# A change to a kernel

A Trainium2 kernel in raw Bass. Each change is traced through the code before it is run; then its result is given, and at the end why.

## The inputs

From the reference program:

~~~python
D_MODEL = 1024
BATCH = 1
SEQ = 128
DEPTH = 2
DEC_BATCH = 1
DEC_SEQ = 128
PAST_LEN = 128
GRID_W = 64
HEAD_DIM = 64
ROPE_THETA = 10000.0
ROPE_FREQS = HEAD_DIM // 4
Q_BLOCK = 128
RMS_EPS = 1e-6
N_EVEN = (DEPTH + 1) // 2
N_ODD = DEPTH // 2
A_Q_HEADS = 8
A_KV_HEADS = 2
A_GROUP = A_Q_HEADS // A_KV_HEADS
B_HEADS = 4
B_V_DIM = 2 * HEAD_DIM
A_Q_W = A_Q_HEADS * HEAD_DIM
A_KV_W = A_KV_HEADS * HEAD_DIM
B_QK_W = B_HEADS * 2 * HEAD_DIM
B_V_W = B_HEADS * B_V_DIM
AB_IN = A_Q_W + 2 * A_KV_W + 2 * B_QK_W + B_V_W
AB_OUT = A_Q_W + B_V_W
AB_SPLITS = (A_Q_W, A_Q_W + A_KV_W, A_Q_W + 2 * A_KV_W, A_Q_W + 2 * A_KV_W + B_QK_W,
             A_Q_W + 2 * A_KV_W + 2 * B_QK_W)
C_HEADS = 16
C_WIDTH = C_HEADS * HEAD_DIM
NA_ROWS = 8
NA_COLS = 16
N_EXPERTS = 16
N_GROUPS = 4
EXPERTS_PER_GROUP = N_EXPERTS // N_GROUPS
TOP_K = 2
D_EXPERT = 1024
kernel_name = 'hybrid_diffusion_prefix_step'
F32 = jnp.float32
~~~

The reference program's inputs, by name, type and shape:

~~~text
x_prompt: float32 [1, 128, 1024]
x_sample: float32 [1, 128, 1024]
cache_a_k: float32 [1, 1, 128, 2, 64]
cache_a_v: float32 [1, 1, 128, 2, 64]
cache_b_k: float32 [1, 1, 128, 4, 2, 64]
cache_b_v: float32 [1, 1, 128, 4, 128]
cache_c_k: float32 [1, 1, 128, 16, 64]
cache_c_v: float32 [1, 1, 128, 16, 64]
c: float32 [1, 1024]
c_ctx: float32 [1024]
w_mod: float32 [2, 1024, 6144]
b_mod: float32 [2, 6144]
norm_mix: float32 [2, 1024]
norm_ffn: float32 [2, 1024]
w_in_ab: float32 [1, 1024, 2304]
w_out_ab: float32 [1, 1024, 1024]
a_q_norm: float32 [1, 64]
a_k_norm: float32 [1, 64]
b_q_norm: float32 [1, 64]
b_k_norm: float32 [1, 64]
lam_q1: float32 [1, 64]
lam_k1: float32 [1, 64]
lam_q2: float32 [1, 64]
lam_k2: float32 [1, 64]
b_subln: float32 [1, 128]
w_in_c: float32 [1, 1024, 3072]
w_out_c: float32 [1, 1024, 1024]
c_q_norm: float32 [1, 64]
c_k_norm: float32 [1, 64]
c_rpb: float32 [1, 16, 15, 31]
w_router: float32 [1024, 16]
b_router: float32 [16]
w_gate: float32 [2, 16, 1024, 1024]
w_up: float32 [2, 16, 1024, 1024]
w_down: float32 [2, 16, 1024, 1024]
~~~

## The kernel

This version passes the check below. Parts that the changes do not touch are left out, as marked.

~~~python
import numpy as np
import concourse.bass as bass
from concourse import mybir
from contextlib import ExitStack
F32 = mybir.dt.float32
I32 = mybir.dt.int32
ALU = mybir.AluOpType
ACT = mybir.ActivationFunctionType
AX = mybir.AxisListType
D = 1024
P = 128
DC = D // P
TT = 2
LAYERS = 2
HD = 64
GRID_W = 64
# ... lines 17 to 21 left out
NE, NG, EG = 16, 4, 4
NA_COLS = 16
LAM_INIT = 0.2
MASKED = -1.0e30
UC = 512
SLOTS = 6
# ... lines 28 to 30 left out
MOE_UNITS = 12
# ... lines 32 to 39 left out
def constants():
# ... lines 41 to 44 left out
    row, lane = np.arange(P)[:, None], np.arange(P)[None, :]
# ... lines 46 to 56 left out
    first = np.clip(col - NA_COLS // 2, 0, GRID_W - NA_COLS)
# ... lines 58 to 62 left out
    for half, pos in enumerate((np.arange(P) // GRID_W, np.arange(P) % GRID_W)):
# ... lines 64 to 112 left out
def psum_jobs():
# ... lines 114 to 139 left out
    def engine(name):
        kind = name[0]
        if kind == "hT":
            return ("act", "dve")[name[4]]
        if kind == "qkv":
            return ("act", "dve")[name[3]]
        if kind == "S":
            return "dve" if name[1:3] == (1, 1) else "act"
        return EMPTIED_BY[kind]
# ... lines 149 to 151 left out
def build(nc, a):
    ctx = ExitStack()
    with ctx:
        def sb(name, shape, dt=F32):
            return ctx.enter_context(nc.sbuf_tensor(name, shape, dt))
# ... lines 157 to 162 stand in the diff
        const = sb("const", [P, NCONST])
        gates = sb("gates", [P, D])
# ... lines 165 to 172 stand in the diff
        cond = sb("cond", [P, DC, 32])
        modc = sb("modc", [P, LAYERS, 4, TT, DC])
        gain = sb("gain", [P, 6, HD])
        subg = sb("subg", [P, P])
        lamv = sb("lamv", [P, 4, HD])
        lamw = sb("lamw", [P, 2, HD])
        lam = sb("lam", [P, 4])
        wr = sb("wr", [P, DC, NE])
# ... lines 181 to 202 left out
        bank = [ctx.enter_context(nc.psum_tensor(f"bank{i}", [P, 512], F32)) for i in range(8)]
        def K(name):
            at, n = CONST[name]
            return const[:, at:at + n]
        qkv = [work[:, 3072 * t:3072 * (t + 1)] for t in range(TT)]
        cache = work[:, 6144:8192]
        QT = work[:, 8192:9216].rearrange("p (c q) -> p c q", c=8)
        KT = work[:, 9216:11264].rearrange("p (c k) -> p c k", c=8)
# ... lines 211 to 216 stand in the diff
        def oT(l, t, c, n=1):
            at = 3072 * t + P * c + (2304 - 4 * P if l == 0 and c >= 4 else 0)
            return work[:, at:at + n * P]
        rot = hT[:, :, :].rearrange("p c n -> p (c n)")
        y = work[:, 0:2048].rearrange("p (t d) -> p t d", t=2)
        htok = work[:, 2048:4096].rearrange("p (t d) -> p t d", t=2)
        hgT = work[:, 4096:5120].rearrange("p (c s) -> p c s", c=8)
        yd = work[:, 5120:6144]
        sg = work[:, 8192:9216]
        hid = work[:, 9216:10240]
        hidT = work[:, 10240:11264].rearrange("p (c s) -> p c s", c=8)
        pick = work[:, 13312:13568].rearrange("p (t s) -> p t s", t=2)
        gpick = work[:, 13568:13824].rearrange("p (t s) -> p t s", t=2)
        GT = work[:, 13824:14080].rearrange("p (t q) -> p t q", t=2)
        filled = sem("bank_filled")
        emptied = {"act": sem("bank_emptied_act"), "dve": sem("bank_emptied_dve")}
        dense_ld = [sem(f"dense_loaded{i}") for i in range(SLOTS)]
        moe_used = [sem(f"moe_used{l}") for l in range(LAYERS)]
        moe_ld = [[sem(f"moe_loaded{l}_{i}") for i in range(SLOTS)] for l in range(LAYERS)]
        ld_const, ld_vec, ld_x, ld_gb, ld_small, ld_router = (
            sem(n) for n in ("ld_const", "ld_vec", "ld_x", "ld_gate_bias", "ld_small", "ld_router"))
        ld_cache = [sem(f"ld_cache{l}") for l in range(LAYERS)]
        ld_bias = sem("ld_bias")
        turns = sem("turns")
        out_kv = [sem(f"out_kv{l}") for l in range(LAYERS)]
# ... lines 242 to 247 left out
        ssq_ready, xn_ready, x_ready = sem("ssq_ready"), sem("xn_ready"), sem("x_ready")
        squares, normed = sem("squares"), sem("qk_normed")
        max_ready, exps_ready, shared, o_ready = (
            sem(n) for n in ("max_ready", "exps_ready", "probs_shared", "o_ready"))
        logit_max, mask_ready, rounds_ready = (sem(n) for n in ("logit_max", "mask_ready", "rounds_ready"))
# ... lines 253 to 259 stand in the diff
            powers["norm", l, 0, 0], powers["norm", l, 0, 1] = ss[:, 0:1], ss[:, 1:2]
            powers["qk", l, 0], powers["qk", l, 1] = hss[:, 0:n], hss[:, 32:32 + n]
            if l == 0:
                powers["sub", 0, 0], powers["sub", 0, 1] = hss[:, 0:4], hss[:, 0:4]
            powers["norm", l, 1, 0], powers["norm", l, 1, 1] = ss[:, 0:1], ss[:, 1:2]
# ... lines 265 to 280 left out
        MOE_AT = [N0 % SLOTS, len(units) % SLOTS]
        def fill(name):
            return number[name] + 1
        def read_at(g):
            kind, l, u = units[g]
            return fill({"mod": ("mod", l, u), "in": ("qkv", l, u, 1), "out": ("wo", l, u, 1)}[kind])
        def emptied_by(name):
            return emptied[engine_of[name]], done_at[name]
        def exps_done(l, t, b):
            return (exps_ready, b + 1) if (l, t) == (1, 1) else emptied_by(("S", l, t, b, 1))
        def bank_of(name):
            return bank[number[name] % 8]
        w_in = [a["w_in_ab"][0], a["w_in_c"][0]]
        w_out = [a["w_out_ab"][0], a["w_out_c"][0]]
        def unit_cols(u):
            kind, l, i = u
            return min(UC, QKV_COLS[l] - i * UC) if kind == "in" else UC
# ... lines 298 to 304 stand in the diff
            def dense(layer, rounds_of_0=None):
                for i, u in enumerate(dense_units(layer)):
                    g = N0 * layer + i
                    if layer == 1 and i < SLOTS:
                        sp.wait_ge(moe_used[0], rounds_of_0 * (PAIRS * MOE_UNITS) + (i + 1))
                    elif g >= SLOTS:
                        sp.wait_ge(filled, read_at(g - SLOTS))
# ... lines 312 to 326 stand in the diff
                        load(k, at[k % 2], n * MOE_UNITS + (k + 1))
                first, later = range(SLOTS), range(SLOTS, MOE_UNITS)
                for k in range(SLOTS):
                    sp.wait_ge(filled, read_at((N0 if l == 0 else len(units)) - SLOTS + k))
                    load(k, (k % 2) * D * D, None)
                sp.wait_ge(rounds_ready, l + 1)
                r_end = sp.value_load(rounds[0:1, 0:1], min_val=1, max_val=ROUNDS_MAX)
                with sp.Fori(0, r_end) as r:
                    with sp.Fori(0, PAIRS - 1) as i:
                        units_of(r * PAIRS + i, i, later)
                        units_of(r * PAIRS + i + 1, i + 1, first)
                    units_of(r * PAIRS + (PAIRS - 1), PAIRS - 1, later)
                    with sp.If(r + 1 < r_end):
                        units_of((r + 1) * PAIRS, 0, first)
# ... lines 341 to 351 stand in the diff
            r0 = experts(0)
            dense(1, r0)
            experts(1)
            for t, name in enumerate(("y_prompt", "y_sample")):
                sp.wait_ge(x_ready, 4 * 4 - 1 + t)
                sp.dma_start(a[name], x[:, t, :]).then_inc(out_y, 16)
            sp.wait_ge(out_y, 32)
        @block.gpsimd
        def _(pool):
# ... lines 361 to 363 left out
            for l in range(LAYERS):
                for kind in range(2):
                    k = 2 * l + kind
                    at = (2 + 3 * kind) * D
                    pool.dma_start(gates[32 * k + 2:32 * k + 3, :], a["b_mod"][l:l + 1, at:at + D]).then_inc(ld_gb, 16)
# ... lines 369 to 371 left out
            for i, name in enumerate(("lam_q1", "lam_k1", "lam_q2", "lam_k2")):
                pool.dma_start(lamv[:, i, :], a[name][0].partition_broadcast(P)).then_inc(ld_small, 16)
            at = 0
            for name in ("cache_a_k", "cache_a_v", "cache_b_k", "cache_b_v"):
                src = a[name][0, 0]
# ... lines 377 to 383 stand in the diff
                pool.wait_ge(power_asked, list(powers).index(which) + 1)
                pool.tensor_tensor(v, v, K("mhalf")[:, 0:v.shape[1]], ALU.pow).then_inc(power_taken, 1)
            pool.wait_ge(ld_const, 16)
            for l in range(LAYERS):
                power("norm", l, 0, 0)
                power("norm", l, 0, 1)
                last = -(-QKV_COLS[l] // UC) - 1
# ... lines 391 to 400 left out
                if l == 1:
                    pool.wait_ge(filled, fill(("qkv", 1, last, 1)))
                    rpb = a["c_rpb"]
                    for r in range(2):
                        for r2 in range(2):
                            src = bass.AP(rpb.tensor, rpb.offset + (r2 - r + 7) * 31 + 15 - 63, [[1, 64], [15 * 31, 16], [1, 64]])
                            pool.dma_start(bias[64 * r:64 * r + 64, :, 64 * r2:64 * r2 + 64], src).then_inc(ld_bias, 16)
                if l == 0:
                    power("sub", 0, 0)
                    power("sub", 0, 1)
                    pool.wait_ge(filled, fill(("O", 0, 1, BATCHES - 1)))
# ... lines 412 to 418 left out
        def _(pe):
            def bank_free(name):
                k = number[name]
                if k >= 8 and k not in after_loop:
                    pe.wait_ge(*emptied_by(jobs[k - 8][0]))
                return bank_of(name)
            def arrived(u):
                g = unit_no[u]
                pe.wait_ge(dense_ld[g % SLOTS], 16 * len([h for h in range(g + 1) if h % SLOTS == g % SLOTS]))
                return ring[g % SLOTS]
            def transposes(name, parts):
                b = bank_free(name)
                for i, src in enumerate(parts):
                    ins = pe.transpose(b[:, i * P:(i + 1) * P], src, K("ident"))
                ins.then_inc(filled, 1)
            def mod(l, u):
                w = arrived(("mod", l, u))
                b = bank_free(("mod", l, u))
                for c in range(DC):
                    j = 32 * (c % 4)
                    ins = pe.matmul(b[j:j + 32, :], cond[:, c, :], w[:, c, :], start=c < 4, stop=c >= 4,
                                    tile_position=(0, j))
                ins.then_inc(filled, 1)
            def add_groups(l, u):
                v, name = u // 2, mod_sum(l, u)
                b = bank_free(name)
                pe.wait_ge(*emptied_by(("mod", l, u)))
                if v in (2, 5):
                    k = 2 * l + v // 5
# ... lines 448 to 461 stand in the diff
                b = bank_free(("qkv", l, u, t))
                for h in range(2):
                    pe.wait_ge(*emptied_by(("hT", l, 0, t, h)))
                for c in range(DC):
                    ins = pe.matmul(b[:, 0:n], hT[:, c, t * P:(t + 1) * P], w[:, c, 0:n], start=c == 0, stop=c == DC - 1)
                ins.then_inc(filled, 1)
            def reverse_bias(i):
                pe.wait_ge(ld_bias, 64)
                pe.matmul(bank_free(("rev", i))[:, :], K("rev"), bias[:, 4 * i:4 * i + 4, :], start=True, stop=True).then_inc(filled, 1)
            def gate_rows(l, kind, u, t):
                name, k = ("gb", l, kind, u, t), 2 * l + kind
                b = bank_free(name)
                pe.wait_ge(ld_gb, 64)
                pe.wait_ge(*emptied_by([n for n, _ in jobs[:number[name]] if n[0] == "modG"][-1]))
                pe.matmul(b[:, :], K("selg")[:, 2 * k + t:2 * k + t + 1].to_broadcast([P, P]),
                          gates[:, u * UC:(u + 1) * UC], start=True, stop=True).then_inc(filled, 1)
            def out_project(l, u, t):
# ... lines 479 to 485 left out
                ins.then_inc(filled, 1)
# ... lines 487 to 491 left out
            def attention(l, t):
# ... lines 493 to 512 left out
                def scores(b):
                    banks = [bank_free(("S", l, t, b, e)) for e in range(2)]
                    for i in range(2):
                        for e in range(2):
                            h = 4 * b + 2 * i + e
                            kc = h // 2 if l == 1 else (h // 4 if h < 8 else 2 + (h - 8) // 2)
                            rows = slice(64 * e, 64 * e + 64)
                            ins = pe.matmul(banks[e][:, i * nk:(i + 1) * nk], QT[rows, h // 2, :], KT[rows, kc, 0:nk],
                                            start=True, stop=True, tile_position=(64 * e, 0))
                            if i == 1:
                                ins.then_inc(filled, 1)
                def values(b):
# ... lines 525 to 536 left out
                    if b == 0:
                        pe.wait_ge(*emptied_by(("qkv", l, -(-QKV_COLS[l] // UC) - 1, t)))
# ... lines 539 to 546 left out
                    elif l == 0:
                        for kc in range(1 + t):
                            for e in range(2):
                                ins = pe.matmul(ob[64 * e:64 * e + 64, 0:2 * P], keys(kc, 640 + HD * b, 128 + HD * b, HD),
                                                pt[:, 4 * kc + 2 * e:4 * kc + 2 * e + 2, :], start=kc == 0, stop=kc == t,
                                                tile_position=(0, 64 * e))
                    else:
                        for i in range(2):
                            for kc in range(1 + t):
                                for e in range(2):
                                    at = HD * (4 * b + 2 * i + e)
                                    ins = pe.matmul(ob[64 * e:64 * e + 64, i * P:(i + 1) * P], keys(kc, 2 * C_W + at, C_W + at, HD),
                                                    pt[:, 4 * kc + 2 * e + i, :], start=kc == 0, stop=kc == t,
                                                    tile_position=(0, 64 * e))
                    ins.then_inc(filled, 1)
# ... lines 562 to 572 left out
            def logits(l, t):
                for h in range(2):
                    pe.wait_ge(*emptied_by(("hT", l, 1, t, h)))
                pe.wait_ge(ld_router, 32)
                b = bank_free(("rt", l, t))
                for c in range(DC):
                    ins = pe.matmul(b[:, 0:NE], hT[:, c, t * P:(t + 1) * P], wr[:, c, :], start=c == 0, stop=c == DC - 1)
                ins.then_inc(filled, 1)
                for h in range(2):
                    transposes(("hk", l, t, h), [hT[:, 4 * h + i, t * P:(t + 1) * P] for i in range(4)])
            def router(l):
# ... lines 584 to 588 left out
                b = bank_free(("pos", l))
                pe.matmul(b[:, 0:16], K("upper"), chosen[:, 0, :], start=True, stop=True)
                pe.matmul(b[:, 16:32], K("upper"), chosen[:, 1, :], start=True, stop=False)
                pe.matmul(b[:, 16:32], K("ones"), chosen[:, 0, :], start=False, stop=True)
                pe.matmul(b[:, 32:48], K("ones"), chosen[:, 0, :], start=True, stop=False)
# ... lines 594 to 602 stand in the diff
                                ins = pe.matmul(bank[h][:, c * P:(c + 1) * P], htok[:, t, at:at + P], pick[:, t, :],
                                                start=t == 0, stop=t == 1)
                        ins.then_inc(m["gathered"], 1)
                def scatter(n):
                    for h in range(2):
                        pe.wait_ge(m[f"yd{h}_ready"], n + 1)
# ... lines 609 to 626 stand in the diff
                for t in range(TT):
# ... lines 628 to 667 stand in the diff
                add_groups(0, u)
            for l in range(LAYERS):
                for t in range(TT):
                    norm(l, 0, t)
                for u in range(-(-QKV_COLS[l] // UC)):
# ... lines 673 to 690 left out
        def _(act):
            def mod(l, u):
                act.wait_ge(filled, fill(("mod", l, u)))
                if 12 * l + u >= 2:
                    pl, pu = divmod(12 * l + u - 2, 12)
                    act.wait_ge(filled, fill(("modG" if pu // 2 in (2, 5) else "modT", pl, pu)))
                act.activation(m4[:, u % 2, :], bank_of(("mod", l, u))[:, :], ACT.Copy).then_inc(emptied["act"], 1)
            def norm(l, kind, t):
                done = 4 * (2 * l + kind)
                act.wait_ge(*((ld_x, 32) if done == 0 else (x_ready, done - (1 - t) * (1 + kind))))
                act.activation(xn[:, t, :], x[:, t, :], ACT.Square, accum_out=ss[:, t:t + 1]).then_inc(ssq_ready, 1)
            def modulate(l, kind, t):
                act.wait_ge(mod_ready, 4 * l + 2 * kind + 2)
                name = ("hT", l, kind, t, 0)
                act.wait_ge(filled, fill(name))
# ... lines 706 to 708 left out
                ins.then_inc(emptied["act"], 1)
            def router(l, t):
                name = ("rt", l, t)
                act.wait_ge(logit_max, TT * l + t + 1)
                act.activation(sco[:, t, :], bank_of(name)[:, 0:NE], ACT.Exp, bias=st2[:, t:t + 1],
                               accum_out=st2[:, 2 + t:3 + t]).then_inc(emptied["act"], 1)
                act.wait_ge(out_kv[l], 64 if l == 0 else 32)
                for h in range(2):
                    name = ("hk", l, t, h)
                    act.wait_ge(filled, fill(name))
                    act.activation(htok[:, t, h * UC:(h + 1) * UC], bank_of(name)[:, :], ACT.Copy).then_inc(emptied["act"], 1)
            def project(l, u, t):
                name, n = ("qkv", l, u, t), unit_cols(("in", l, u))
                act.wait_ge(filled, fill(name))
                act.activation(qkv[0][:, u * UC:u * UC + n], bank_of(name)[:, 0:n], ACT.Copy).then_inc(emptied["act"], 1)
# ... lines 724 to 733 left out
            def transposed(l, t):
                own = P * t
                for i in range(2 + K_JOBS[l, t]):
                    name = ("T", l, t, i)
                    act.wait_ge(filled, fill(name))
                    src = bank_of(name)[:, :].rearrange("p (c q) -> p c q", c=4)
                    if i < 2:
                        dst = QT[:, 4 * i:4 * i + 4, :]
                    elif l == 1:
                        at = 0 if i >= 4 else own
                        dst = KT[:, 4 * (i % 2):4 * (i % 2) + 4, at:at + P]
                    elif i == 2:
# ... lines 746 to 749 left out
                        ins.then_inc(emptied["act"], 1)
                        continue
                    else:
                        at = 0 if i == 4 else own
                        dst = KT[:, 2:6, at:at + P]
                    act.activation(dst, src, ACT.Copy).then_inc(emptied["act"], 1)
            def exps(l, t, b):
# ... lines 757 to 759 left out
                if b >= 2:
                    act.wait_ge(filled, fill(("PT", l, t, b - 2, pt_jobs(l, t, b - 2) - 1)))
                for e in range(2):
                    for i in range(2):
                        j = 2 * e + i
                        src = bank_of(("S", l, t, b, e))[:, i * nk:(i + 1) * nk] if banked else sc[:, b % 2, j, :]
                        ins = act.activation(PR[:, b % 2, j, 0:nk], src, ACT.Exp, bias=nm[:, b % 2, j:j + 1],
                                             scale=SCALE, accum_out=rs[:, b % 2, j:j + 1])
                    if banked:
                        ins.then_inc(emptied["act"], 1)
                if not banked:
                    ins.then_inc(exps_ready, 1)
            def probs_transposed(l, t, b):
                heads = 2 if l == 0 and b >= 2 else 4
                per = heads * (1 + t) // pt_jobs(l, t, b)
                for k in range(pt_jobs(l, t, b)):
                    name = ("PT", l, t, b, k)
                    act.wait_ge(filled, fill(name))
                    act.activation(PTs[:, b % 2, k * per:(k + 1) * per, :],
                                   bank_of(name)[:, 0:per * P].rearrange("p (c q) -> p c q", c=per),
                                   ACT.Copy).then_inc(emptied["act"], 1)
            def spread_gate(l, kind, u, t):
                name = ("gb", l, kind, u, t)
                act.wait_ge(filled, fill(name))
                if 2 * l + kind:
                    act.wait_ge(x_ready, 4 * (2 * l + kind))
                act.activation(gbuf[:, 2 * t + u, :], bank_of(name)[:, :], ACT.Copy).then_inc(emptied["act"], 1)
# ... lines 787 to 790 left out
            def experts(l):
# ... lines 792 to 794 left out
                act.activation(yd[:, UC:2 * UC], const[:, 0:UC], ACT.Copy, scale=0.0).then_inc(m["yd1_ready"], 1)
                def gathered(n):
                    for h in range(2):
                        act.wait_ge(m["gathered"], 2 * n + h + 1)
                        act.activation(hgT[:, 4 * h:4 * h + 4, :], bank[h][:, :].rearrange("p (c s) -> p c s", c=4),
                                       ACT.Copy).then_inc(m["hg_ready"], 1)
                def hidden_transposed(n, h):
                    act.wait_ge(m["ht_done"], 2 * n + h + 1)
# ... lines 803 to 816 stand in the diff
                    hidden_transposed(n, 1)
                    act.wait_ge(moe_used[l], n * MOE_UNITS + (SLOTS + 12))
                    act.activation(yd[:, UC:2 * UC], bank[7][:, :], ACT.Copy).then_inc(m["yd1_ready"], 1)
            act.wait_ge(*emptied_by(("vecT",)))
            act.activation(sig[:, :], vT[:, 0:16], ACT.Sigmoid).then_inc(sig_ready, 1)
# ... lines 822 to 825 left out
            for l in range(LAYERS):
# ... lines 827 to 834 left out
                for t in range(TT):
# ... lines 836 to 845 left out
                    if l == 0:
                        act.wait_ge(filled, fill(("oT", 0, t)))
                        act.activation(oT(0, t, 4, 4), bank_of(("oT", 0, t))[:, :], ACT.Copy).then_inc(emptied["act"], 1)
# ... lines 849 to 861 left out
        def _(dve):
# ... lines 863 to 867 left out
            def ask(which, n):
                v = powers[which]
                dve.tensor_scalar(v, v, 1.0 / n, EPS, ALU.mult, ALU.add).then_inc(power_asked, 1)
# ... lines 871 to 875 left out
            def mod(l, u):
                v = u // 2
                if v in (2, 5):
                    name, k = ("modG", l, u), 2 * l + v // 5
                    dve.wait_ge(filled, fill(name))
# ... lines 881 to 896 stand in the diff
                rms_inverse(("norm", l, kind, t), D)
                dve.tensor_scalar(xn[:, t, :], x[:, t, :], ss[:, t:t + 1], None, ALU.mult).then_inc(xn_ready, 1)
            def modulate(l, kind, t):
                dve.wait_ge(mod_ready, 4 * l + 2 * kind + 2)
                name = ("hT", l, kind, t, 1)
                dve.wait_ge(filled, fill(name))
                for c in range(4):
                    ins = dve.tensor_scalar(hT[:, 4 + c, t * P:(t + 1) * P], bank_of(name)[:, c * P:(c + 1) * P],
                                            modc[:, l, 2 * kind + 1, t, 4 + c:5 + c], modc[:, l, 2 * kind, t, 4 + c:5 + c],
                                            ALU.mult, ALU.add)
                ins.then_inc(emptied["dve"], 1)
            def largest_logit(l, t):
                name = ("rt", l, t)
                dve.wait_ge(filled, fill(name))
                then(dve.tensor_reduce(st2[:, t:t + 1], bank_of(name)[:, 0:NE], AX.X, ALU.max))
                dve.tensor_scalar(st2[:, t:t + 1], st2[:, t:t + 1], -1.0, None, ALU.mult).then_inc(logit_max, 1)
            def project(l, u, t):
                name, n = ("qkv", l, u, t), unit_cols(("in", l, u))
                dve.wait_ge(filled, fill(name))
                dve.tensor_copy(qkv[1][:, u * UC:u * UC + n], bank_of(name)[:, 0:n]).then_inc(emptied["dve"], 1)
# ... lines 917 to 960 left out
            def maxima(l, t, b):
# ... lines 962 to 964 left out
                for e in range(2):
                    name = ("S", l, t, b, e)
                    dve.wait_ge(filled, fill(name))
                    s = bank_of(name)[:, 0:2 * nk].rearrange("p (h k) -> p h k", h=2)
                    if (l, t) == (1, 1):
                        dve.tensor_copy(sc[:, b % 2, 2 * e:2 * e + 2, 0:P], s[:, :, 0:P])
                        dve.tensor_tensor(sc[:, b % 2, 2 * e:2 * e + 2, P:2 * P], s[:, :, P:2 * P],
                                          bias[:, 4 * b + e:4 * b + e + 3:2, :], ALU.add).then_inc(emptied["dve"], 1)
# ... lines 973 to 976 left out
                dve.tensor_scalar(nm[:, b % 2, :], nm[:, b % 2, :], SCALE, None, ALU.mult).then_inc(max_ready, 1)
# ... lines 978 to 993 left out
            def outputs(l, t, b):
                name = ("O", l, t, b)
                dve.wait_ge(filled, fill(name))
                at = 768 + 256 * (b - 2)
                dst = qkv[t][:, at:at + 256] if l == 0 and b >= 2 else oT(l, t, 2 * b, 2)
                dve.tensor_copy(dst, bank_of(name)[:, 0:256]).then_inc(emptied["dve"], 1)
            def sub_norm(t):
# ... lines 1001 to 1007 left out
                dve.tensor_tensor(v, v, subg[:, :].unsqueeze(1).to_broadcast([P, 4, 2 * HD]), ALU.mult).then_inc(o_ready, 1)
            def out_project(l, u, t):
                name, k, cols = ("wo", l, u, t), 2 * t + u, slice(u * UC, (u + 1) * UC)
                dve.wait_ge(*emptied_by(("gb", l, 0, u, t)))
                dve.wait_ge(filled, fill(name))
                dve.tensor_tensor(tmp[:, k % 2, :], bank_of(name)[:, :], gbuf[:, k, :], ALU.mult).then_inc(emptied["dve"], 1)
                dve.wait_ge(*emptied_by(name))
                dve.tensor_tensor(x[:, t, cols], x[:, t, cols], tmp[:, k % 2, :], ALU.add).then_inc(x_ready, 1)
            def reverse_bias(i):
                name, part = ("rev", i), bias[:, 4 * i:4 * i + 4, :]
                over_heads = lambda v: v.unsqueeze(1).to_broadcast([P, 4, P])
                dve.wait_ge(filled, fill(name))
                dve.tensor_tensor(part, bank_of(name)[:, :].rearrange("p (h k) -> p h k", h=4), over_heads(K("mask8")),
                                  ALU.mult).then_inc(emptied["dve"], 1)
# ... lines 1022 to 1040 left out
            def router(l):
                flat = lambda v: v[:, :, :].rearrange("p t e -> p (t e)")
# ... lines 1043 to 1054 left out
                dve.tensor_tensor(flat(chosen).rearrange("p (g i) -> p g i", i=EG), flat(top).rearrange("p (g i) -> p g i", i=EG),
                                  cnt8[:, :].unsqueeze(2).to_broadcast([P, TT * NG, EG]), ALU.mult).then_inc(mask_ready, 1)
# ... lines 1057 to 1069 left out
                dve.wait_ge(filled, fill(name))
# ... lines 1071 to 1073 left out
                dve.tensor_reduce(cnt[:, 0:1], b[:, 32:48], AX.X, ALU.max).then_inc(emptied["dve"], 1)
                dve.wait_ge(*emptied_by(name))
                for t in range(TT):
                    ins = dve.tensor_tensor(table(slot_t, t), by_rounds(slot_of[:, t, :]), K("before").rearrange("p (r e) -> p r e", e=NE), ALU.add)
                then(ins)
            def clear(l):
                dve.wait_ge(out_kv[l], 64 if l == 0 else 32)
                dve.memset(work[:, 0:2048], 0.0)
                dve.memset(GT[:, :, :], 0.0).then_inc(M[l]["y_zeroed"], 1)
                dve.memset(yd[:, 0:UC], 0.0).then_inc(M[l]["yd0_ready"], 1)
            def count_rounds(l):
                then(dve.tensor_scalar(cmp[:, 0:ROUNDS_MAX - 1], K("thr"), cnt[:, 0:1], None, ALU.is_lt))
                then(dve.tensor_reduce(cnt[:, 1:2], cmp[:, 0:ROUNDS_MAX - 1], AX.X, ALU.add))
                dve.tensor_scalar(rounds[:, :], cnt[:, 1:2], 1.0, None, ALU.add).then_inc(rounds_ready, 1)
                dve.wait_ge(rounds_ready, l + 1)
            def experts(l):
                m = M[l]
                def one_hots(n):
                    for t in range(TT):
                        for e in range(2):
                            col = bass.ds(2 * n + e, 1)
                            dve.tensor_scalar(pick[:, t, CAP * e:CAP * e + CAP], K("iota"), slot_t[:, t, col], None, ALU.is_equal)
# ... lines 1096 to 1108 stand in the diff
                            dve.wait_ge(m["scattered"], 4 * n + (2 * h + t + 1))
                            cols = slice(h * UC, (h + 1) * UC)
                            dve.tensor_tensor(y[:, t, cols], y[:, t, cols], bank[4 + 2 * t + h][:, :], ALU.add).then_inc(m["y_added"], 1)
                one_hots(0)
# ... lines 1113 to 1124 stand in the diff
                for u in range(2):
                    for t in range(TT):
                        cols = slice(u * UC, (u + 1) * UC)
                        dve.wait_ge(*emptied_by(("gb", l, 1, u, t)))
                        then(dve.tensor_tensor(tmp[:, t, :], y[:, t, cols], gbuf[:, 2 * t + u, :], ALU.mult))
                        ins = dve.tensor_tensor(x[:, t, cols], x[:, t, cols], tmp[:, t, :], ALU.add)
                then(ins)
                for u in range(2):
                    for t in range(TT):
                        cols = slice(u * UC, (u + 1) * UC)
                        dve.wait_ge(m["scattered"], 4 * last + (2 * u + t + 1))
                        dve.tensor_tensor(tmp[:, t, :], bank[4 + 2 * t + u][:, :], gbuf[:, 2 * t + u, :], ALU.mult).then_inc(m["y_added"], 1)
                        dve.wait_ge(m["y_added"], 4 * last + (2 * u + t + 1))
# ... lines 1138 to 1144 stand in the diff
                              sig[:, :].rearrange("p (t c) -> p t c", t=2), ALU.mult).then_inc(cond_ready, 1)
            for t in range(TT):
                norm(0, 0, t)
            for u in range(4):
                mod(0, u)
            for l in range(LAYERS):
# ... lines 1151 to 1154 left out
                if l == 0:
                    dve.wait_ge(ld_small, 16 * 11)
                    then(dve.tensor_tensor(lamw[:, :, :], lamv[:, 0:4:2, :], lamv[:, 1:4:2, :], ALU.mult))
                    dve.tensor_reduce(lam[:, 0:2], lamw[:, :, :], AX.X, ALU.add).then_inc(lam_dot, 1)
                    then(dve.tensor_scalar(subg[:, :], subg[:, :], 1.0 - LAM_INIT, None, ALU.mult))
# ... lines 1160 to 1214 left out
def kernel(**inputs):
# ... lines 1216 to 1225 left out
    for name, shape in _OUTS:
        flat = nc.dram_tensor("out_" + name, (P, int(np.prod(shape)) // P), F32, kind="ExternalOutput").ap()
# ... lines 1228 to 1231 left out
~~~

## The check

Each version is built for the chip and then run in the instruction-level simulator with its race detector on. The run must end, and the outputs must be finite and agree with the reference within bounds. A version can fail by a data race, a semaphore race, a deadlock, NaN or inf, wrong values, a read of memory that it has not written, or a refusal by the build. The simulator fills memory that was never written with NaN and refuses most reads of bytes that still belong to an earlier tile. The race detector takes semaphore waits and drains, with what follows from them, as order. Queue order serves between TensorE's matmuls and transposes, except in the row-tile case below; on another engine it does not order a compute instruction's write after an earlier compute instruction's read, whatever the distance. It also counts as data races, when nothing orders them, two engines on one PSUM bank and 32-partition quadrant, reads included; two matmuls from different row tiles of one tiling mode into one bank and quadrant; and two Pool instructions in which different Q7 cores both read or both write the same 16 partitions, the cores being counted from each operand's start partition. A wait on an engine's compute instruction covers its earlier compute instructions. Most reads of SBUF or PSUM bytes last written under another tensor's name are refused, padding included.

## Change 1, to the kernel above

~~~diff
--- before.py
+++ after.py
@@ -157,6 +157,7 @@
         def sem(name):
             return ctx.enter_context(nc.semaphore(name))
         ring = [sb(f"ring{i}", [P, DC, UC]) for i in range(SLOTS)]
+        rows4 = [r[:, :, :].rearrange("p c n -> p (c n)").rearrange("p (c n) -> p c n", c=4) for r in ring]
         x = sb("x", [P, TT, D])
         hT = sb("hT", [P, DC, TT * P])
         work = sb("work", [P, 15360])
@@ -165,8 +166,6 @@
         gbuf = sb("gbuf", [P, 4, UC])
         tmp = sb("tmp", [P, 2, UC])
         m4 = sb("m4", [P, 2, UC])
-        vecs = sb("vecs", [48, P])
-        bvec = sb("bvec", [96, P])
         vT = sb("vT", [P, 48])
         bT = sb("bT", [P, 96])
         sig = sb("sig", [P, 16])
@@ -211,6 +210,7 @@
         PR = work[:, 11264:13312].rearrange("p (b h k) -> p b h k", b=2, h=4)
         PTs = work[:, 13312:15360].rearrange("p (b h q) -> p b h q", b=2, h=8)
         xn = work[:, 11264:13312].rearrange("p (t d) -> p t d", t=2)
+        vecs, bvec = work[0:6, 13312:13312 + D], work[0:12, 13312 + D:13312 + 2 * D]
         scratch = [work[:, 11264:13312], work[:, 13312:15360]]
         bias = hT[:, :, :].rearrange("p c n -> p (c n)").rearrange("p (h k) -> p h k", h=16)
         sc = work[:, 1024:3072].rearrange("p (b h k) -> p b h k", b=2, h=4)
@@ -253,7 +253,7 @@
         dve_step = sem("dve_step")
         M = [{n: sem(f"{n}{l}") for n in (
             "y_zeroed", "picked", "gathered", "hg_ready", "sig_done", "hid_done", "scattered", "y_added",
-            "gt_done", "gt_ready", "ht_done", "ht_ready", "yd0_ready", "yd1_ready", "loop_step")} for l in range(LAYERS)]
+            "gt_done", "gt_ready", "ht_done", "ht_ready", "yd0_ready", "yd1_ready", "gate_half", "up_half", "down_half", "gate_taken")} for l in range(LAYERS)]
         powers = {}
         for l in range(LAYERS):
             n = sum(hi - lo for lo, hi in SPANS[l]) // HD
@@ -298,7 +298,12 @@
         def unit_src(u):
             kind, l, i = u
             w = {"mod": a["w_mod"][l], "in": w_in[l], "out": w_out[l]}[kind]
-            return w[:, i * UC:i * UC + unit_cols(u)].rearrange("(c p) n -> p c n", p=P)
+            order = "(c p) n -> p c n" if kind == "out" else "(p c) n -> p c n"
+            return w[:, i * UC:i * UC + unit_cols(u)].rearrange(order, p=P)
+        def channels(v, c):
+            return v.rearrange("r (p c) -> r c p", c=8)[:, c, :]
+        def quarter(v, h, c):
+            return v[:, UC * h:UC * (h + 1)].rearrange("r (p c) -> r c p", c=4)[:, c, :]
         block = ctx.enter_context(nc.Block())
         @block.sync
         def _(sp):
@@ -312,15 +317,16 @@
                     sp.dma_start(ring[g % SLOTS][:, :, 0:unit_cols(u)], unit_src(u)).then_inc(dense_ld[g % SLOTS], 16)
             def experts(l):
                 def load(k, at, wait):
-                    w, half = [(a["w_gate"], 0), (a["w_up"], 0), (a["w_gate"], 1), (a["w_up"], 1),
+                    w, half = [(a["w_gate"], 0), (a["w_gate"], 1), (a["w_up"], 0), (a["w_up"], 1),
                                (a["w_down"], 0), (a["w_down"], 1)][k // 2]
                     flat = w[l].rearrange("e k n -> (e k n)")[bass.ds(at, D * D)]
-                    src = flat.rearrange("(c p n) -> p c n", p=P, n=D)[:, :, half * UC:(half + 1) * UC]
+                    order = "(h p r) -> h p r" if k >= 8 else "(p h r) -> h p r"
+                    src = flat.rearrange(order, h=2, p=P)[half]
                     slot = (MOE_AT[l] + k) % SLOTS
                     if wait is not None:
                         sp.wait_ge(moe_used[l], wait)
                         sp.sem_inc(turns, 1)
-                    sp.dma_start(ring[slot][:, :, :], src).then_inc(moe_ld[l][slot], 16)
+                    sp.dma_start(ring[slot][:, :, :].rearrange("p c n -> p (c n)"), src).then_inc(moe_ld[l][slot], 16)
                 def units_of(n, i, which):
                     at = [sp.snap(i * (2 * D * D) + e * D * D) for e in range(2)]
                     for k in which:
@@ -341,11 +347,11 @@
                     sp.nop()
                 return r_end
             sp.dma_start(const[:, :], a["tables"]).then_inc(ld_const, 16)
-            for row, src in ((0, a["c_ctx"]), (8, a["c"]), (16, a["norm_mix"]), (32, a["norm_ffn"])):
-                n = 16 if row >= 16 else 8
-                flat = src if len(src.shape) == 1 else src.rearrange("a b -> (a b)")
-                sp.dma_start(vecs[row:row + n, :], flat.rearrange("(r p) -> r p", p=P)).then_inc(ld_vec, 16)
-            sp.dma_start(bvec[:, :], a["b_mod"].rearrange("l (r p) -> (l r) p", p=P)).then_inc(ld_vec, 16)
+            for row, src in ((0, a["c_ctx"]), (1, a["c"]), (2, a["norm_mix"]), (4, a["norm_ffn"])):
+                n = 2 if row >= 2 else 1
+                src = src.rearrange("(r p) -> r p", p=D) if len(src.shape) == 1 else src
+                sp.dma_start(vecs[row:row + n, :], src).then_inc(ld_vec, 16)
+            sp.dma_start(bvec, a["b_mod"].rearrange("l (r p) -> (l r) p", p=D)).then_inc(ld_vec, 16)
             for t, name in enumerate(("x_prompt", "x_sample")):
                 sp.dma_start(x[:, t, :], a[name][0]).then_inc(ld_x, 16)
             dense(0)
@@ -377,7 +383,7 @@
                 src = src.rearrange("k h s d -> k (h s d)") if len(src.shape) == 4 else src.rearrange("k h d -> k (h d)")
                 pool.dma_start(cache[:, at:at + src.shape[1]], src).then_inc(ld_cache[0], 16)
                 at += src.shape[1]
-            pool.dma_start(wr[:, :, :], a["w_router"].rearrange("(c p) e -> p c e", p=P)).then_inc(ld_router, 16)
+            pool.dma_start(wr[:, :, :], a["w_router"].rearrange("(p c) e -> p c e", p=P)).then_inc(ld_router, 16)
             pool.dma_start(br[:, :], a["b_router"].partition_broadcast(P)).then_inc(ld_router, 16)
             def power(*which):
                 v = powers[which]
@@ -448,14 +454,15 @@
                     ins = pe.matmul(b[32 * k:32 * k + 32, :], K("sel2"), m4[:, u % 2, :], start=True, stop=True,
                                     tile_position=(0, 32 * k))
                 else:
-                    for c in range(4):
-                        ins = pe.matmul(b[:, 2 * c:2 * c + 2], m4[:, u % 2, c * P:(c + 1) * P], K("sel2")[:, 0:2],
-                                        start=True, stop=True)
+                    r0 = 64 * (u % 2)
+                    for c in range(DC):
+                        ins = pe.matmul(b[r0:r0 + 64, 2 * c:2 * c + 2], channels(m4[:, u % 2, :], c), K("sel2")[:, 0:2],
+                                        start=True, stop=True, tile_position=(0, r0))
                 ins.then_inc(filled, 1)
             def norm(l, kind, t):
                 pe.wait_ge(xn_ready, 4 * l + 2 * kind + t + 1)
                 for h in range(2):
-                    transposes(("hT", l, kind, t, h), [xn[:, t, (4 * h + i) * P:(4 * h + i + 1) * P] for i in range(4)])
+                    transposes(("hT", l, kind, t, h), [channels(xn[:, t, :], 4 * h + i) for i in range(4)])
             def project(l, u, t):
                 w = arrived(("in", l, u))
                 n = unit_cols(("in", l, u))
@@ -594,9 +601,11 @@
                 pe.matmul(b[:, 32:48], K("ones"), chosen[:, 1, :], start=False, stop=True).then_inc(filled, 1)
             def experts(l):
                 m = M[l]
-                def gather(n):
+                def gather(n, first=False):
                     pe.wait_ge(m["picked"], n + 1)
                     for h in range(2):
+                        if not first:
+                            pe.wait_ge(m["gate_taken"], 2 * n + h - 1)
                         for c in range(4):
                             for t in range(TT):
                                 at = (4 * h + c) * P
@@ -609,18 +618,27 @@
                         for t in range(TT):
                             pe.matmul(bank[4 + 2 * t + h][:, :], GT[:, t, :], yd[:, h * UC:(h + 1) * UC],
                                       start=True, stop=True).then_inc(m["scattered"], 1)
-                def product(n, k, b, lhs, halves=None):
+                def product(n, k, banks, lhs, ready, half_done=None):
                     slots = [(MOE_AT[l] + k + e) % SLOTS for e in range(2)]
+                    h = k // 2 % 2
                     for e in range(2):
                         pe.wait_ge(moe_ld[l][slots[e]], 32 * n + 16 * (1 + k // SLOTS))
-                    for c in range(DC):
-                        if halves and c % 4 == 0:
-                            pe.wait_ge(halves, 2 * n + (1 + c // 4))
-                        for e in range(2):
-                            ins = pe.matmul(bank[b][64 * e:64 * e + 64, :], lhs[:, c, 64 * e:64 * e + 64], ring[slots[e]][:, c, :],
-                                            start=c == 0, stop=c == DC - 1, tile_position=(0, 64 * e))
-                            if c == DC - 1:
-                                ins.then_inc(moe_used[l], 1)
+                    pe.wait_ge(ready, 2 * n + 1 + h)
+                    for j in range(2):
+                        for c in range(4):
+                            for e in range(2):
+                                ins = pe.matmul(bank[banks[j]][64 * e:64 * e + 64, :], lhs[:, 4 * h + c, 64 * e:64 * e + 64],
+                                                rows4[slots[e]][:, c, j * UC:(j + 1) * UC],
+                                                start=(h, c) == (0, 0), stop=(h, c) == (1, 3), tile_position=(0, 64 * e))
+                                if (j, c) == (1, 3):
+                                    ins.then_inc(moe_used[l], 1)
+                        if half_done and j == 0:
+                            ins.then_inc(half_done, 1)
+                def hidden_transposed(n, h):
+                    pe.wait_ge(m["hid_done"], 2 * n + h + 1)
+                    for c in range(4):
+                        ins = pe.transpose(bank[4 + h][:, c * P:(c + 1) * P], quarter(hid, h, c), K("ident"))
+                    ins.then_inc(m["ht_done"], 1)
                 last = number[("pos", l)]
                 for k in range(last - 7, last + 1):
                     pe.wait_ge(*emptied_by(jobs[k][0]))
@@ -628,40 +646,36 @@
                     for h in range(2):
                         pe.wait_ge(*emptied_by(("hk", l, t, h)))
                 pe.sem_inc(moe_used[l], SLOTS)
-                gather(0)
+                gather(0, first=True)
                 pe.wait_ge(m["y_zeroed"], 1)
                 pe.wait_ge(rounds_ready, l + 1)
                 r_end = pe.value_load(rounds[0:1, 0:1], min_val=1, max_val=ROUNDS_MAX)
                 with pe.Fori(0, r_end * PAIRS) as n:
-                    product(n, 0, 0, hgT, m["hg_ready"])
-                    product(n, 2, 1, hgT)
+                    product(n, 0, (0, 1), hgT, m["hg_ready"])
                     scatter(n)
                     for t in range(TT):
                         ins = pe.transpose(bank[3][:, t * P:(t + 1) * P], gpick[:, t, :], K("ident"))
                     ins.then_inc(m["gt_done"], 1)
-                    product(n, 4, 2, hgT)
+                    product(n, 2, (0, 1), hgT, m["hg_ready"], m["gate_half"])
                     pe.wait_ge(m["gt_ready"], n + 1)
-                    product(n, 6, 3, hgT)
-                    pe.wait_ge(m["hid_done"], 2 * n + 1)
+                    product(n, 4, (2, 3), hgT, m["hg_ready"])
+                    product(n, 6, (2, 3), hgT, m["hg_ready"], m["up_half"])
                     pe.wait_ge(m["y_added"], 4 * n + 4)
-                    for c in range(4):
-                        ins = pe.transpose(bank[4][:, c * P:(c + 1) * P], hid[:, c * P:(c + 1) * P], K("ident"))
-                    ins.then_inc(m["ht_done"], 1)
+                    hidden_transposed(n, 0)
                     gather(n + 1)
-                    pe.wait_ge(m["hid_done"], 2 * n + 2)
-                    for c in range(4):
-                        ins = pe.transpose(bank[5][:, c * P:(c + 1) * P], hid[:, (4 + c) * P:(5 + c) * P], K("ident"))
-                    ins.then_inc(m["ht_done"], 1)
-                    pe.wait_ge(m["ht_ready"], 2 * n + 2)
-                    product(n, 8, 6, hidT)
-                    product(n, 10, 7, hidT)
+                    hidden_transposed(n, 1)
+                    product(n, 8, (6, 7), hidT, m["ht_ready"])
+                    product(n, 10, (6, 7), hidT, m["ht_ready"], m["down_half"])
                 scatter(r_end * PAIRS)
                 pe.wait_ge(m["y_added"], r_end * (4 * PAIRS) + 4)
                 pe.wait_ge(m["hg_ready"], r_end * (2 * PAIRS) + 2)
             pe.wait_ge(ld_const, 16)
             pe.wait_ge(ld_vec, 80)
-            pe.transpose(bank_free(("vecT",))[:, 0:48], vecs[:, :], K("ident")[0:48, 0:48]).then_inc(filled, 1)
-            pe.transpose(bank_free(("bT",))[:, 0:96], bvec[:, :], K("ident")[0:96, 0:96]).then_inc(filled, 1)
+            for name, rows in ((("vecT",), vecs), (("bT",), bvec)):
+                n, b = rows.shape[0], bank_free(name)
+                for c in range(DC):
+                    ins = pe.transpose(b[:, c * n:(c + 1) * n], channels(rows, c), K("ident")[0:n, 0:n])
+                ins.then_inc(filled, 1)
             pe.wait_ge(cond_ready, 1)
             for u in range(4):
                 mod(0, u)
@@ -803,14 +817,17 @@
                     act.activation(hidT[:, 4 * h:4 * h + 4, :], bank[4 + h][:, :].rearrange("p (c s) -> p c s", c=4),
                                    ACT.Copy).then_inc(m["ht_ready"], 1)
                 def sigmoid(n, h):
-                    act.wait_ge(moe_used[l], n * MOE_UNITS + (SLOTS + 4 * h + 2))
-                    act.activation(sg[:, h * UC:(h + 1) * UC], bank[2 * h][:, :], ACT.Sigmoid).then_inc(m["sig_done"], 1)
+                    if h == 0:
+                        act.wait_ge(m["gate_half"], n + 1)
+                    else:
+                        act.wait_ge(moe_used[l], n * MOE_UNITS + (SLOTS + 4))
+                    act.activation(sg[:, h * UC:(h + 1) * UC], bank[h][:, :], ACT.Sigmoid).then_inc(m["sig_done"], 1)
                 gathered(0)
                 with act.Fori(0, r_end * PAIRS) as n:
-                    sigmoid(n, 0)
                     act.wait_ge(m["gt_done"], n + 1)
                     act.activation(GT[:, :, :], bank[3][:, 0:2 * P].rearrange("p (t q) -> p t q", t=2),
                                    ACT.Copy).then_inc(m["gt_ready"], 1)
+                    sigmoid(n, 0)
                     sigmoid(n, 1)
                     hidden_transposed(n, 0)
                     gathered(n + 1)
@@ -881,16 +898,16 @@
                     at = (u % 2) * UC
                     dve.tensor_copy(gates[32 * k:32 * k + 2, at:at + UC], bank_of(name)[32 * k:32 * k + 2, :]).then_inc(emptied["dve"], 1)
                     return
-                name, v4, c0 = ("modT", l, u), v - v // 3, 4 * (u % 2)
+                name, v4, rows = ("modT", l, u), v - v // 3, slice(64 * (u % 2), 64 * (u % 2) + 64)
                 dve.wait_ge(filled, fill(name))
-                dst = modc[:, l, v4, :, c0:c0 + 4]
-                bias_cols = bT[:, 48 * l + 8 * v + c0:48 * l + 8 * v + c0 + 4]
-                dve.tensor_tensor(dst, bank_of(name)[:, 0:8].rearrange("p (c t) -> p t c", t=2),
-                                  bias_cols.unsqueeze(1).to_broadcast([P, TT, 4]), ALU.add).then_inc(emptied["dve"], 1)
+                dst = modc[rows, l, v4, :, :]
+                bias_cols = bT[rows, 48 * l + 8 * v:48 * l + 8 * v + 8]
+                dve.tensor_tensor(dst, bank_of(name)[rows, 0:16].rearrange("p (c t) -> p t c", t=2),
+                                  bias_cols.unsqueeze(1).to_broadcast([64, TT, DC]), ALU.add).then_inc(emptied["dve"], 1)
                 if v4 % 2:
-                    g0 = 16 + 16 * (v4 // 2) + 8 * l + c0
+                    g0 = 16 + 16 * (v4 // 2) + 8 * l
                     dve.wait_ge(*emptied_by(name))
-                    dve.scalar_tensor_tensor(out=dst, in0=dst, scalar=1.0, in1=vT[:, g0:g0 + 4].unsqueeze(1).to_broadcast([P, TT, 4]),
+                    dve.scalar_tensor_tensor(out=dst, in0=dst, scalar=1.0, in1=vT[rows, g0:g0 + 8].unsqueeze(1).to_broadcast([64, TT, DC]),
                                              op0=ALU.add, op1=ALU.mult).then_inc(mod_ready, 1)
             def norm(l, kind, t):
                 dve.wait_ge(ssq_ready, 2 * (2 * l + kind) + t + 1)
@@ -1096,13 +1113,18 @@
                             ins = dve.tensor_scalar(gpick[:, t, CAP * e:CAP * e + CAP], K("iota"), slot_t[:, t, col], gate_t[:, t, col],
                                                     ALU.is_equal, ALU.mult)
                     ins.then_inc(m["picked"], 1)
-                def hidden(n, h):
+                def gated(n, h):
                     dve.wait_ge(m["sig_done"], 2 * n + h + 1)
                     half = slice(h * UC, (h + 1) * UC)
-                    dve.tensor_tensor(hid[:, half], sg[:, half], bank[2 * h][:, :], ALU.mult).then_inc(m["loop_step"], 1)
-                    dve.wait_ge(m["loop_step"], 2 * n + h + 1)
-                    dve.wait_ge(moe_used[l], n * MOE_UNITS + (SLOTS + 4 * h + 4))
-                    dve.tensor_tensor(hid[:, half], hid[:, half], bank[2 * h + 1][:, :], ALU.mult).then_inc(m["hid_done"], 1)
+                    dve.tensor_tensor(hid[:, half], sg[:, half], bank[h][:, :], ALU.mult).then_inc(m["gate_taken"], 1)
+                def hidden(n, h):
+                    dve.wait_ge(m["gate_taken"], 2 * n + h + 1)
+                    half = slice(h * UC, (h + 1) * UC)
+                    if h == 0:
+                        dve.wait_ge(m["up_half"], n + 1)
+                    else:
+                        dve.wait_ge(moe_used[l], n * MOE_UNITS + (SLOTS + 8))
+                    dve.tensor_tensor(hid[:, half], hid[:, half], bank[2 + h][:, :], ALU.mult).then_inc(m["hid_done"], 1)
                 def add_scattered(n):
                     for h in range(2):
                         for t in range(TT):
@@ -1113,12 +1135,14 @@
                 count_rounds(l)
                 r_end = dve.value_load(rounds[0:1, 0:1], min_val=1, max_val=ROUNDS_MAX)
                 with dve.Fori(0, r_end * PAIRS) as n:
-                    hidden(n, 0)
                     add_scattered(n)
                     dve.wait_ge(m["gt_done"], n + 1)
                     one_hots(n + 1)
+                    gated(n, 0)
+                    gated(n, 1)
+                    hidden(n, 0)
                     hidden(n, 1)
-                    dve.wait_ge(moe_used[l], n * MOE_UNITS + (SLOTS + 10))
+                    dve.wait_ge(m["down_half"], n + 1)
                     dve.tensor_copy(yd[:, 0:UC], bank[6][:, :]).then_inc(m["yd0_ready"], 1)
                 last = r_end * PAIRS
                 dve.wait_ge(m["y_added"], 4 * last)
@@ -1138,7 +1162,8 @@
                         dve.tensor_tensor(x[:, t, cols], x[:, t, cols], tmp[:, t, :], ALU.add).then_inc(x_ready, 1)
             for name, dst in ((("vecT",), vT), (("bT",), bT)):
                 dve.wait_ge(filled, fill(name))
-                dve.tensor_copy(dst[:, :], bank_of(name)[:, 0:dst.shape[1]]).then_inc(emptied["dve"], 1)
+                dve.tensor_copy(dst[:, :].rearrange("p (r c) -> p c r", c=DC),
+                                bank_of(name)[:, 0:dst.shape[1]].rearrange("p (c r) -> p c r", c=DC)).then_inc(emptied["dve"], 1)
             dve.wait_ge(sig_ready, 1)
             dve.wait_ge(cleared, 2)
             dve.tensor_tensor(cond[:, :, 0:2].rearrange("p c t -> p t c"), vT[:, 0:16].rearrange("p (t c) -> p t c", t=2),
~~~

### Trace

1. The diff, hunk by hunk:
- New `rows4`, a view of each ring slot as [P, 4, 1024].
- `vecs` and `bvec` leave their own tensors for `work[0:6, 13312:14336]` and `work[0:12, 14336:15360]`.
- `loop_step` goes; `gate_half`, `up_half`, `down_half`, `gate_taken` come.
- `unit_src` reads "(p c) n" for mod and in; helpers `channels` and `quarter`.
- Expert loads: order gate0, gate1, up0, up1, down0, down1, each a half of the rows.
- Vector loads: 6 and 12 rows of 1024, ld_vec; router weight in "(p c)".
- `add_groups`: 64 output rows at `r0`, 8 column pairs. `norm`: strided transposes.
- `gather`: waits on gate_taken. `product`: two banks per call, one wait on `ready`. `hidden_transposed` on PE.
- PE loop: bank pairs (0,1), (2,3), (6,7).
- ACT: sigmoid reads `bank[h]`, GT copy first.
- DVE: modT on 64 rows; `gated`/`hidden`; loop order; vT/bT copies permuted.

2. Channel order. `channels` takes 8p+c. `vecs` has 6 rows, so `b[:, c*n:(c+1)*n]` fills 48 columns, and the DVE copy turns (c r) into (r c): vT column 8r+c. Rows 0 and 1 are c_ctx and c, 2-3 norm_mix, 4-5 norm_ffn, so `g0 = 16 + 16 * (v4 // 2) + 8 * l` selects the right row. bT: 12*8 = 96 columns, column 48l+8v+c. Both fit. cond holds channel 8p+c, as the mod weight does.

3. Does add_groups place the right half? Unit u holds columns 512(u%2)+8p'+c, p' in 0..63, so global partition 64(u%2)+p', which is `r0 + p'`. The lhsT is [128, 64] with step 8, the output 64 partitions at 0 or 64, and tile_position (0, r0) matches. DVE reads `[rows, 0:16]` as (c t), 8 pairs. The operands all start on the same partition. It closes.

4. Are the bytes of `vecs` in `work` safe? Five DMAs give ld_vec 80 and PE waits for 80 before the transposes. Later users of 13312:15360 (PTs, scratch[1], pick, gpick, GT) come after the first four projection units. ACT and DVE reach them after waits on `filled`, beyond the bT job. The writes and reads all carry the name `work`. Any use in the left-out lines 361-363 is unseen.

5. Norm and router. hT chunk c holds channel 8p+c, matching w_in and wr. The hk transposes make htok column 128C+p equal channel 8p+C; gather reads `at = (4 * h + c) * P`, so hgT chunk C has channel 8p+C. "(p h r)" with r = 4096 gives weight row 8p+4h+c, used with `lhs[:, 4 * h + c]`. This matches.

6. Down weights: "(h p r)" gives row 512h+4p+c; `quarter(hid, h, c)` gives hidden 512h+4p+c in hidT chunk 4h+c. This matches. For k = 0, 2, 4, 6, 8, 10, `h = k // 2 % 2` gives 0, 1, 0, 1, 0, 1, as the loads do.

7. Accumulation. Bank 0 starts at (h, c) = (0, 0) in product 0 and stops in product 2. Between them come scatter (banks 4-7) and the transposes of gpick (bank 3), so no start falls in banks 0 or 1. The two e tiles lie in different quadrants, so neither clears the other's bits. Bank 3 is restarted in product 4 after `pe.wait_ge(m["gt_ready"], n + 1)`.

8. Who last read the banks that product 0 writes? Trip n = 0, PE in order: `gather(0, first=True)` writes bank 0, increments gathered to 1, writes bank 1, increments gathered to 2. ACT in `gathered(0)`: wait gathered 1, copy bank 0, hg_ready 1; wait gathered 2, copy bank 1, hg_ready 2.
PE then waits y_zeroed 1 (DVE), rounds_ready l+1 (DVE), and both moe_ld (DMA). In product(0, 0, (0, 1), ...) h = 0, so `pe.wait_ge(ready, 2 * n + 1 + h)` is hg_ready ≥ 1. That covers only the copy of bank 0.
j = 0 writes bank 0. j = 1 writes `bank[banks[1]]`, bank 1, with start at c = 0. Nothing has waited for hg_ready 2. Does another wait imply it? The first trip's DVE waits (clear, count_rounds, one_hots) come from routing and never pass through ACT's second copy. The moe_ld waits for the first six slots depend on `filled` from before the loop. yd1_ready is waited on only in the following scatter, and ACT's increment for it precedes gathered(0) anyway.
So PE's write to bank 1 is unordered with ACT's read of bank 1, in all four quadrants. The old product 0 wrote bank 0 alone and passed 2n+2 at c = 4 before bank 1 was touched; that wait has gone.

9. Middle trips: is the same place covered? ACT runs hidden_transposed(n, 0), gathered(n+1), hidden_transposed(n, 1). PE's product(n, 10) waits ht_ready 2n+2, after both copies of gathered(n+1). Trip n+1 is therefore ordered, and only trip 0 of each layer is open. The Trainium skill's PSUM page says that TensorE writing and ScalarE reading one bank and quadrant at once raises a collision with no arbitration, so this is no benign overlap.

10. Remaining loop edges. gather(n+1) waits gate_taken 2n+1+h, after sigmoid and gated read bank h. Bank 3's next write by the gpick transposes follows hid_done 2n+2. Bank 7 in product 8 follows y_added 4n+4, and its old copy precedes scatter through yd1_ready. Sigmoid 0 reads bank 0 after gate_half, while PE works in bank 1; sigmoid 1 waits SLOTS+4, counts 2+2. `hidden(n, 1)` waits SLOTS+8, four products. ACT's final yd1 waits SLOTS+12. These agree.

11. Deadlock? PE scatter(0) needs yd0 and yd1, set before the loops; DVE add_scattered precedes gated; PE's y_added wait needs only scatter. ACT's GT copy precedes the gates and needs gt_done, incremented before product 2. The chain has no cycle.

12. Weighing: layout, counts and operand forms hold. The one fault is trip 0, where product 0 writes bank 1 on hg_ready ≥ 1 alone while ACT's second gathered copy is unordered. The semaphores leave it open on every schedule, and it appears in layer 0's expert loop before any output is compared. The forecast is a data race on a PSUM bank.

Verdict before the run: it fails with a data race (chance of passing: 4 in 100).

### Result

The version failed with a data race.

~~~text
PsumBankConflict: PSUM bank conflict (core 0): Activation READ(bank1) and the earlier PE WRITE(bank1) both use PSUM bank 1, partitions 0-31, and nothing orders them: the earlier instruction is PE instruction #689 and engine Activation is only synchronized with PE instructions through #680.
Prior Instruction I-1689 :  PE Matmult out=[dt.float32@bank1_set:[[512, 64], [1, 512]]] in=[dt.float32@ring1_set+512:[[4096, 128], [1, 512]], dt.float32@work_set+4096:[[15360, 128], [1, 64]]] start_tensor_calc=True stop_tensor_calc=False tile_size=(128, 64) tile_position=(0, 0) 
Current Instruction I-2950 : ACT Activation wait:S[gathered0]>=2 out=[dt.float32@work_set+4608:[[15360, 128], [1, 512]]] in=[dt.float32@bank1_set:[[512, 128], [1, 512]], 0, 1, 0] func=ActivationFunctionType.Copy  update:S[hg_ready0]++1
~~~

## Trying a fix

Step 8 found this fault. I-1689 is the first matmul of product 0 into bank 1, on ring1 and chunk 0 of `hgT`; I-2950 is the ACT copy waiting for gathered0 ≥ 2. PE must wait for `hg_ready` 2 once, before the loop, since step 9 holds for later trips.

~~~diff
--- before.py
+++ after.py
@@ -648,4 +648,5 @@
                 pe.sem_inc(moe_used[l], SLOTS)
                 gather(0, first=True)
+                pe.wait_ge(m["hg_ready"], 2)
                 pe.wait_ge(m["y_zeroed"], 1)
                 pe.wait_ge(rounds_ready, l + 1)
~~~

The count 2 is reached only after ACT has copied both banks, and `gather(0, first=True)` supplies both `gathered` increments before PE waits, so no cycle arises. Later trips keep their order through `ht_ready` 2n+2. The helper serves both layers. The remaining risk is a fault that the early stop hid: a later loop edge, a count or a channel order. The bank, buffer and count edges recounted from the code show none. Chance of passing: 90 in 100.

The patched version passed the check.

The run confirms that one wait before the loop closes the race and that no later fault stopped the check; the patched version was not run on a chip. It is a cure. "PE must wait" there "before the loop" is too strong: a wait in `product`, before the bank 1 half of the first product, would also serve. The patch gives up the first trip's overlap of the bank 0 half with the bank 1 copy.

## Why change 1 failed

The deciding rule is the check's: two engines on one PSUM bank and quadrant need an order, reads included. The Trainium skill's PSUM page supports it. Before the change product 0 wrote bank 0 alone, and its own wait for the second half of `hgT` came before any product wrote bank 1.

A chip is exposed too. By that page an overlap of a TensorE write and a ScalarE read raises `PSUM_COLLISION` and can give wrong data. A copy that comes late, after the overwrite, would put product values into `hgT`. How often the timing permits either on a chip is not run.

The trace in hindsight. The forecast of a data race on a PSUM bank was right. Steps 8 and 9 are the deciding steps, and both hold: the first trip of each layer was open, and one wait per layer, placed before the loop, was enough.

Step 4 rested partly on left-out lines, both for other uses of the `work` range and for the order of its later users. The patched version keeps the rest of the change, so its pass settles in the simulator the doubts on layout, bank reuse, `work` reuse and deadlock in steps 2 to 7, 10 and 11.

To carry over. When a product that filled one PSUM bank is split to fill two, check in every loop trip, the first included, that the last access of another engine to the second bank is ordered before the first matmul there. A wait on the first half's count covers only the bank copied by then.
